# A change to a kernel

A Trainium2 kernel in Tile for eight cores. Each change is traced through the code before it is run; then its result is given, and at the end why.

## The inputs

From the reference program:

~~~python
D_MODEL = 1024
BATCH = 1
SEQ = 256
DEPTH = 2
GRID_W = 64
HEAD_DIM = 64
ATTN_HEADS = 8
ATTN_KV_HEADS = 2
ATTN_WIDTH = ATTN_HEADS * HEAD_DIM
KV_WIDTH = ATTN_KV_HEADS * HEAD_DIM
HY_HEADS = 4
HY_WIDTH = HY_HEADS * HEAD_DIM
HY_ORDER = 2
FN_GROUPS = 4
FN_WIDTH = FN_GROUPS * HEAD_DIM
D_MIX = ATTN_WIDTH + HY_WIDTH + FN_WIDTH
HY_PROJ = (HY_ORDER + 1) * HY_WIDTH
IN_COLS = ATTN_WIDTH + 2 * KV_WIDTH + HY_PROJ + FN_WIDTH
Q_BLOCK = 128
ROPE_THETA = 10000.0
SHORT_CONV = 3
HY_BANDS = 8
HY_POS_FEATS = 1 + 2 * HY_BANDS
HY_FILTER_WIDTH = 64
HY_FILTERS = HY_ORDER * 2 * HY_WIDTH
HY_FAST_DECAY_PCT = 0.3
HY_SLOW_DECAY_PCT = 1.5
HY_DECAY_TARGET = 1e-2
PEER_KEYS = 128
PEER_EXPERTS = PEER_KEYS * PEER_KEYS
PEER_HEADS = 8
PEER_DK = 256
PEER_TOPK = 16
PEER_TOKEN_BLOCK = 128
EPS = 1e-6
kernel_name = 'hybrid_attn_hyena_fnet_peer_encoder'
~~~

The reference program's inputs, by name, type and shape, before any split over the cores:

~~~text
x: bfloat16 [1, 256, 1024]
norm1_g: bfloat16 [2, 1024]
w_in: bfloat16 [2, 1024, 1792]
q_norm_g: bfloat16 [2, 64]
k_norm_g: bfloat16 [2, 64]
hy_conv_w: bfloat16 [2, 3, 768]
hy_conv_b: bfloat16 [2, 768]
hy_w1: bfloat16 [2, 17, 64]
hy_b1: bfloat16 [2, 64]
hy_freq1: bfloat16 [2, 64]
hy_w2: bfloat16 [2, 64, 64]
hy_b2: bfloat16 [2, 64]
hy_freq2: bfloat16 [2, 64]
hy_w3: bfloat16 [2, 64, 1024]
hy_bias: bfloat16 [2, 2, 256]
fn_w: bfloat16 [2, 4, 64, 64]
fn_b: bfloat16 [2, 256]
mix_norm_g: bfloat16 [2, 1024]
w_out: bfloat16 [2, 1024, 1024]
norm2_g: bfloat16 [2, 1024]
peer_w_query: bfloat16 [2, 1024, 2048]
peer_sub_keys: bfloat16 [2, 2, 8, 128, 128]
peer_u: bfloat16 [2, 16384, 1024]
peer_v: bfloat16 [2, 16384, 1024]
final_g: bfloat16 [1024]
~~~

## The kernel

This version passes the check below. Parts that the changes do not touch are left out, as marked.

~~~python
import math
import numpy as np
import ml_dtypes
import concourse.bass as bass
from concourse import mybir
from concourse.kernels.custom_comms.mesh import tile_mesh_allgather_device, tile_mesh_alltoall_device
BF = mybir.dt.bfloat16
F32 = mybir.dt.float32
U16 = mybir.dt.uint16
OP = mybir.AluOpType
AF = mybir.ActivationFunctionType
AX = mybir.AxisListType
G8 = [list(range(8))]
EPS = 1e-6
ALL = ("core_a", "core_b", "hbm")
def input_shard_spec():
    return {
        "peer_u": (None, ALL, None),
        "peer_v": (None, ALL, None),
        "w_out": (None, None, ALL),
        "peer_w_query": (None, None, ALL),
        "peer_sub_keys": (None, None, ALL, None, None),
        "fn_w": (None, ("core_a", "core_b"), None, "hbm"),
        "fn_b": (None, ALL),
        "hy_bias": (None, None, ALL),
    }
def consts():
# ... lines 28 to 45 left out
    iota = np.tile(np.arange(128)[None], (128, 1))
    gi = np.zeros((128, 4)); gi[:64, 0] = 1 / 512; gi[:64, 1] = 1 / 512; gi[64:96, 2] = 1 / 256; gi[96:, 3] = 1 / 256
    on = np.ones((128, 128))
# ... lines 49 to 52 left out
    col = np.tile(np.arange(64), 4).astype(np.float64)
# ... lines 54 to 67 left out
def kernel(tc, ins, outs):
    nc = tc.nc
    C = {k: nc.inline_tensor(v, name="cst_" + k) for k, v in consts().items()}
    pid = nc.sync.partition_id()
    pools = []
    def pool(name, bufs=1, **kw):
        p = tc.tile_pool(name=name, bufs=bufs, **kw)
        pools.append(p)
        return p.__enter__()
# ... lines 77 to 81 left out
    ps = pool("ps", space=bass.MemoryType.PSUM)
    cnt = [0]
    def acc(shape, dt=F32):
        cnt[0] += 1
        return ps.tile(shape, dt, tag="acc", bufs=4, name=f"acc{cnt[0]}")
    def trp(shape, dt=BF, tag="tr"):
        cnt[0] += 1
        return ps.tile(shape, dt, tag=tag, bufs=2, name=f"{tag}{cnt[0]}")
    def st(shape, dt, tag, bufs=1, p=None):
        cnt[0] += 1
        return (p or sp).tile(shape, dt, tag=tag, bufs=bufs, name=f"{tag}_{cnt[0]}")
    V, S, T, GP = nc.vector, nc.scalar, nc.tensor, nc.gpsimd
# ... lines 94 to 96 left out
    SLOW = dict(allow_slow_non_contiguous=True)
    W = [dict() for _ in range(2)]
# ... lines 99 to 104 left out
    mats = cp.tile([128, 900], BF, name="mats")
# ... lines 106 to 109 left out
    w1f = cp.tile([17, 2, 64], F32, name="w1f")
    w1 = cp.tile([17, 2, 64], BF, name="w1")
    dma2(out=w1[:], in_=ins["hy_w1"].rearrange("l k c -> k l c"))
    zt = cp.tile([17, 256], F32, name="zt")
    dma2(out=zt[:], in_=C["z"][:, :])
    bb = cp.tile([128, 4], BF, name="bb")
    for i, n in enumerate(("hy_b1", "hy_freq1", "hy_b2", "hy_freq2")):
        dma3(out=bb[:, i:i + 1], in_=ins[n].rearrange("l k -> (l k)").unsqueeze(1), **SLOW)
    w2 = cp.tile([128, 64], BF, name="w2")
    dma3(out=w2[:], in_=ins["hy_w2"].rearrange("l k c -> (l k) c"))
    w2f = cp.tile([128, 128], F32, name="w2f")
    GP.memset(w2f[:], 0.0)
    def wp_win(l):
        W[l]["win"] = wp.tile([128, 8, 352], BF, name=f"win{l}")
        return W[l]["win"]
    def load_win(l, q1, p1, q2, p2):
        w = W[l]
        wi = ins["w_in"][l].rearrange("(k p) c -> p k c", p=128)
        win = w.get("win") or wp_win(l)
        q1(out=win[:, :, 0:64], in_=wi[:, :, bass.ds(p1 * 64, 64)])
        q2(out=win[:, :, 64:128], in_=wi[:, :, bass.ds(512 + (p2 // 4) * 64, 64)])
        q1(out=win[:, :, 128:192], in_=wi[:, :, bass.ds(640 + (p1 // 4) * 64, 64)])
        for j in range(3):
            q, pp = ((q2, p2), (q1, p1), (q2, p2))[j]
            q(out=win[:, :, 192 + 32 * j:224 + 32 * j], in_=wi[:, :, bass.ds(768 + 256 * j + pp * 32, 32)])
        q1(out=win[:, :, 288:352], in_=wi[:, :, bass.ds(1536 + (p1 // 2) * 64, 64)])
    load_win(0, dma, pid, dma, pid)
    qkg = cp.tile([128, 2, 2, 64], BF, name="qkg")
    dma(out=qkg[:, :, 0], in_=ins["q_norm_g"][:, :].partition_broadcast(128))
    dma(out=qkg[:, :, 1], in_=ins["k_norm_g"][:, :].partition_broadcast(128))
    ropet = cp.tile([128, 256], F32, name="ropet")
    dma(out=ropet[:], in_=C["rope"][:, :])
    decay = cp.tile([128, 2, 32], F32, name="decay")
    dma(out=decay[:], in_=C["decay"][:, :, bass.ds(pid * 32, 32)])
    w3 = cp.tile([128, 4, 32], BF, name="w3")
    dma(out=w3[:], in_=ins["hy_w3"].rearrange("l k (o c) -> (l k) o c", o=4)[:, :, bass.ds(pid * 32, 32)])
    hb = cp.tile([128, 2, 64], BF, name="hb")
    dma(out=hb[:], in_=ins["hy_bias"].rearrange("l o c -> l (o c)").partition_broadcast(128))
    cw = cp.tile([128, 2, 3, 3, 32], BF, name="cw")
# ... lines 149 to 151 left out
    NU = 5
    OB = 2
    def load_u0(k):
        u = st([128, 2, 1024], BF, "u", NU, up)
        dma(out=u[:], in_=ins["peer_u"][0, 256 * k:256 * k + 256].rearrange("(i p) d -> p i d", p=128))
        W[0].setdefault("u", []).append(u)
    load_u0(0)
    dft = cp.tile([128, 3, 2, 2, 256], BF, name="dft")
    dma(out=dft[:].rearrange("p a b c f -> p (a b c f)"), in_=C["dft"][:, :])
    FW, IV, FL = dft[:, 0], dft[:, 1], dft[:, 2]
    load_u0(1)
    xo = cp.tile([128, 2, 128], BF, name="xo")
    dma(out=xo[:], in_=x_in[:, bass.ds(pid * 128, 128)].rearrange("(t p) d -> p t d", p=128))
    cb = cp.tile([1, 2, 3, 32], BF, name="cb")
    dma(out=cb[:], in_=ins["hy_conv_b"].rearrange("l (a c) -> l a c", a=3)[:, :, bass.ds(pid * 32, 32)].unsqueeze(0))
    dd = cp.tile([64, 128], BF, name="dd")
    dma3(out=dd[:], in_=C["dd"][:, :])
    fnw = cp.tile([64, 2, 32], BF, name="fnw")
    dma3(out=fnw[:], in_=ins["fn_w"].rearrange("l o k c -> k (l o) c"))
    colb = cp.tile([128, 4], BF, name="colb")
# ... lines 172 to 177 left out
    col = cp.tile([128, 4], F32, name="col")
    grow = cp.tile([128, 4, 128], BF, name="grow")
# ... lines 180 to 182 left out
    sel = cp.tile([128, 16], BF, name="sel")
    dma(out=sel[:], in_=C["mats"][:, bass.ds(pid * 16, 16)])
    def load_mid(l):
        w = W[l]
        wo = ins["w_out"][l]
        w["wout"] = wt = wp.tile([128, 8, 128], BF, name=f"wout{l}")
        dma(out=wt[0:64], in_=wo[0:512].rearrange("(s p) c -> p s c", p=64))
        dma(out=wt[64:96], in_=wo[512:768].rearrange("(s p) c -> p s c", p=32))
        dma(out=wt[96:128], in_=wo[768:1024].rearrange("(s p) c -> p s c", p=32))
        w["wq"] = wq = st([128, 8, 256], BF, "wq")
        dma(out=wq[:], in_=ins["peer_w_query"][l].rearrange("(k p) c -> p k c", p=128))
        w["keys"] = kt = wp.tile([128, 2, 128], BF, name=f"keys{l}")
        dma(out=kt[:], in_=ins["peer_sub_keys"][l, :, 0].rearrange("a k d -> k a d"))
    turn = [0]
    class Exchange:
        def __init__(self, *outs):
            turn[0] ^= 1
            self.cm = tc.collective(replica_groups=G8, shared_outs=list(outs), sems=len(outs), stream="ab"[turn[0]])
            self.cc = self.cm.__enter__()
            self.sems = list(self.cc.sems)
            self.left = len(outs)
        def send(self, out, src, wait=True, **kw):
            sem = self.sems.pop(0)
            self.cc.remote_dma_broadcast_einops(out, src, remote_sem=sem, **kw)
            w = lambda: self.cc.wait_inc(sem, 16, acquire=[out])
            return w() if wait else w
        def gather(self, out, src, pat="R p f -> S p R f", wait=True):
            return self.send(out, src, wait, repeat=pat)
        def swap(self, out, src):
            self.send(out, src, rearrange="R P S F -> S P R F")
        def close(self):
            self.cm.__exit__(None, None, None)
    def hold(dst, src):
        GP.tensor_copy(dst, src)
    def load_u(l, ks, after=None):
        W[l].setdefault("u", [])
        for k in ks:
            u = st([128, 2, 1024], BF, "u", NU, up)
            if after is not None:
                hold(u[0:1, 0, 0:1], after)
            dma(out=u[:], in_=ins["peer_u"][l, 256 * k:256 * k + 256].rearrange("(i p) d -> p i d", p=128))
            W[l]["u"].append(u)
    def load_v(l, ks, after=None):
        W[l].setdefault("v", [])
        for k in ks:
            v = st([128, 4, 1024], BF, "v", 4, vp)
            if after is not None:
                hold(v[0:1, 0, 0:1], after)
            dma(out=v[:], in_=ins["peer_v"][l, 512 * k:512 * k + 512].rearrange("(i p) d -> p i d", p=128))
            W[l]["v"].append(v)
    nhalf = cp.tile([128, 16], F32, name="nhalf")
    GP.memset(nhalf[:], -0.5)
    def rsq(dst, src, n):
        GP.tensor_tensor(dst, src, nhalf[:, 0:n], OP.pow)
    def prep_small():
        tcs = cp.tile([128, 2, 2, 4, 64], F32, name="tcs")
        g4 = qkg[:].rearrange("p l q d -> p (l q) d")
        sw = qkg[:].rearrange("p l q (a h i) -> p (l q) a h i", a=2, h=2)
        for t in range(2):
            co = ropet[:, 64 * t:64 * t + 64]
            si = ropet[:, 128 + 64 * t:128 + 64 * t + 64]
            GP.tensor_tensor(tcs[:, t, 0], g4, co.unsqueeze(1).to_broadcast([128, 4, 64]), OP.mult)
            so = tcs[:, t, 1].rearrange("p q (a h i) -> p q a h i", a=2, h=2)
            sv = si.rearrange("p (a h i) -> p a h i", a=2, h=2)
            for h in range(2):
                GP.tensor_tensor(so[:, :, :, h], sw[:, :, :, 1 - h], sv[:, :, h].unsqueeze(1).to_broadcast([128, 4, 2, 16]), OP.mult)
        return tcs
    def prep_cd():
        a = trp([64, 2, 2, 32], F32, "uu")
        for l in range(2):
            for i in range(2):
                T.matmul(a[:, l, i], dd[:, 64 * i:64 * i + 64], fnw[:, l], start=True, stop=True)
        cdw = cp.tile([64, 2, 64], BF, name="cdw")
        V.tensor_copy(cdw[:], a[:].rearrange("p l a c -> p l (a c)"))
        return cdw
    spec = {}
    def prep_filter():
        GP.tensor_copy(w1f[:], w1[:])
        for l in range(2):
            GP.tensor_copy(w2f[64 * l:64 * l + 64, 64 * l:64 * l + 64], w2[64 * l:64 * l + 64, :])
        bbf = st([128, 4], F32, "bbf")
        GP.tensor_copy(bbf[:], bb[:])
        GP.tensor_scalar(bbf[:, 1:2], bbf[:, 1:2], 0.5 / math.pi, None, OP.mult)
        GP.tensor_scalar(bbf[:, 3:4], bbf[:, 3:4], 0.5 / math.pi, None, OP.mult)
        def sine(out, pre, b, f):
            u = st([128, 256], F32, "hs", 2)
            V.tensor_scalar(u[:], pre, bbf[:, b:b + 1], bbf[:, f:f + 1], OP.add, OP.mult)
            k = st([128, 256], F32, "hs", 2)
            V.tensor_scalar(k[:], u[:], 12582912.0, 12582912.0, OP.add, OP.subtract)
            V.tensor_tensor(u[:], u[:], k[:], OP.subtract)
            S.activation(out, u[:], AF.Sin, scale=6.283185)
# ... lines 274 to 278 left out
        h2 = st([128, 256], BF, "h2")
        a = trp([128, 256], F32, "uu"); T.matmul(a[:], w2f[:], h1[:], start=True, stop=True)
        yield
        sine(h2[:], a[:], 2, 3)
        yield
        h3 = st([128, 2, 2, 2, 2, 32], F32, "sco")
        a3 = [trp([128, 2, 4, 32], F32, "uu") for _ in range(2)]
        for t in range(2):
            for l in range(2):
                T.matmul(a3[l][:, t].rearrange("p o c -> p (o c)"), h2[64 * l:64 * l + 64, 128 * t:128 * t + 128],
                         w3[64 * l:64 * l + 64].rearrange("k o c -> k (o c)"), start=True, stop=True)
        for t in range(2):
            for l in range(2):
                V.tensor_tensor(h3[:, t, l].rearrange("p a b c -> p (a b) c"), a3[l][:, t],
                                decay[:, t].unsqueeze(1).to_broadcast([128, 4, 32]), OP.mult)
        sq = st([128, 2, 256], BF, "rk")
        S.activation(sq[:], h3[:].rearrange("p t l a b c -> p t (l a b c)"), AF.Square)
        GP.memset(h3[0:1, 0, :, :, 1], 0.0)
        pd = st([128, 2, 2, 4, 32], BF, "qs", 2)
        yield
        for t in range(2):
            h = h3[:, t].rearrange("p l a b c -> p (l a) b c")
            GP.tensor_tensor(pd[:, t, 0], h[:, :, 0], h[:, :, 1], OP.add)
            GP.tensor_tensor(pd[:, t, 1], h[:, :, 0], h[:, :, 1], OP.subtract)
        sqd = st([128, 2, 4, 32], BF, "sqd")
        s5 = sq[:].rearrange("p t (a b c) -> p t a b c", b=2, c=32)
        for t in range(2):
            V.tensor_tensor(sqd[:, t], s5[:, t, :, 0], s5[:, t, :, 1], OP.add)
        a = trp([128, 1], F32, "uu")
        for t in range(2):
            T.matmul(a[:], sqd[:, t].rearrange("p a c -> p (a c)"), ones[:, 0:1], start=t == 0, stop=t == 1)
        n2 = st([128, 1], F32, "n2")
        V.tensor_scalar(n2[:], a[:], EPS, None, OP.add)
        r1 = st([128, 1], F32, "r1")
        rsq(r1[:], n2[:], 1)
        a = trp([128, 2, 2, 128], F32, "uu")
        for fc in range(2):
            for cs in range(2):
                for t in range(2):
                    T.matmul(a[:, fc, cs], FW[:, t, cs, 128 * fc:128 * fc + 128],
                             pd[:, t, cs].rearrange("p o c -> p (o c)"), start=t == 0, stop=t == 1)
        yield
        kk = cp.tile([128, 2, 2, 2, 2, 32], F32, name="kk")
        nk = cp.tile([128, 2, 2, 2, 2, 32], F32, name="nk")
        eye32 = st([128, 128], F32, "eye32")
        GP.tensor_copy(eye32[:], ident)
        rnb = st([128, 128], F32, "rnb")
        V.tensor_copy(rnb[:], r1[:].to_broadcast([128, 128]))
        b = trp([128, 128], F32, "uu")
        T.matmul(b[:], rnb[:], eye32[:], start=True, stop=True)
        rn = st([128, 128], F32, "rn")
        S.copy(rn[:], b[:])
        k4 = kk[:].rearrange("p f s l o c -> p (f s) (l o c)")
        V.tensor_tensor(k4, a[:].rearrange("p f s c -> p (f s) c"), rn[:].unsqueeze(1).to_broadcast([128, 4, 128]), OP.mult)
        kf = kk[:].rearrange("p f s l o c -> p f s (l o c)")
        nf = nk[:].rearrange("p f s l o c -> p f s (l o c)")
        V.tensor_tensor(kf[:, :, 0], kf[:, :, 0], hb[:].rearrange("p l c -> p (l c)").unsqueeze(1).to_broadcast([128, 2, 128]), OP.add)
        S.copy(nf[:, :, 0], kf[:, :, 1])
        V.tensor_scalar(nf[:, :, 1], kf[:, :, 1], -1.0, None, OP.mult)
        spec.update(kk=kk, nk=nk)
        yield
    bg = [iter(())]
    cd = []
    def step():
        next(bg[0], None)
    def prep_k(l):
        kT = st([128, 2, 128], BF, "kT")
        tr = trp([128, 2, 128])
        for p in range(2):
            T.transpose(tr[:, p], W[l]["keys"][:, p], ident)
        S.copy(kT[:], tr[:])
        W[l]["kT"] = kT
    def prep_u(l):
# ... lines 352 to 354 left out
        for c in range(8):
            ut = st([128, 8, 2, 128], BF, f"ut{c}", 1, up)
            w["ut"].append(ut)
            u = w["u"][c]
            for k4 in range(2):
                deep = fst["deep"]
                tr = trp([128, 4, 2, 128], BF) if deep == "tr" else acc([128, 4, 2, 128], BF) if deep and n % 2 else trp([128, 4, 2, 128], BF, "uu")
                for kk in range(4):
                    k = 4 * k4 + kk
                    for i in range(2):
                        T.transpose(tr[:, kk, i], u[:, i, 128 * k:128 * k + 128], ident)
                (V.tensor_copy if n % 2 and not act_only[0] else S.copy)(ut[:, 4 * k4:4 * k4 + 4], tr[:])
                n += 1
                yield n
    filler = [iter(())]
    act_only = [False]
    fst = dict(n=0, deep=False)
    def fill(n, deep=False):
        for _ in range(n):
            fst["deep"] = deep
            if next(filler[0], None) is not None:
                fst["n"] += 1
    def need(n):
        fill(max(0, n - fst["n"]))
    def warm(n, tag="uu"):
        a = trp([128, 512], F32, tag)
        for _ in range(n):
            T.matmul(a[:], ident, dft[:, 0].rearrange("p a b f -> p (a b f)")[:, 0:512], start=True, stop=True)
    def xtile():
        t32 = st([128, 8, 65], F32, "xT", 2)
        return t32, t32[:].bitcast(BF)
    def first_x():
        junk = st([128, 1024], BF, "oj", OB)
        ss, xT = [], []
        xg = st([128, 2, 1024], BF, "mg")
        for t in range(2):
# ... lines 391 to 405 left out
        return xT, [xo[:, 0], xo[:, 1]], ss
    def rms_of(ss, eng=None):
        s = st([128, 1], F32, "ms", 2)
        (eng or V).tensor_scalar(s[:], ss, 1.0 / 1024, EPS, OP.mult, OP.add)
        r = st([128, 1], F32, "r", 2)
        rsq(r[:], s[:], 1)
        return s, r
    def got_rms(x):
        ss = st([128, 1], F32, "ss", 2)
        V.reduce_sum(ss[:], x[:, :, 128:130].bitcast(F32).rearrange("p r s -> p s r"), axis=AX.X)
        return ss
    class Send:
        def __init__(self, g, rows=False):
            self.g, self.rows = g, rows
            self.o32, self.yg = {}, {}
        def put(self, t, y):
            o = self.o32[t] = st([128, 65], F32, "ob", 2)
            b = o[:].bitcast(BF)[:, 0:128]
            if not self.rows:
                self.yg[t] = st([128, 128], BF, "yg", 2)
                b = self.yg[t][:]
            V.tensor_tensor(b, y, self.g, OP.mult)
            junk = st([128, 128], BF, "sqj")
            S.activation(junk[:], y, AF.Square, accum_out=o[:, 64:65])
        def go(self, t, ex, x):
            if not self.rows:
                tr = trp([128, 128])
                T.transpose(tr[:], self.yg[t][:], ident)
                V.tensor_copy(self.o32[t][:].bitcast(BF)[:, 0:128], tr[:])
            ex.gather(x[0][:], self.o32[t][:])
            return x[1]
    def mixer(l, xT, own, ss):
# ... lines 438 to 453 left out
        def proj_f():
            for t in range(2):
                for k in range(8):
                    T.matmul(pf[:, 128 * t:128 * t + 128], win[:, k, 288:352], xT[t][:, k, 0:128], start=k == 0, stop=k == 7)
# ... lines 458 to 461 left out
        for t in range(2):
# ... lines 463 to 470 left out
            V.reduce_sum(s4[:], sq[:], axis=AX.X)
            V.scalar_tensor_tensor(s4[:], s4[:], 1.0 / 64, e2[t][:].to_broadcast([128, 2]), OP.mult, OP.add)
            r4 = st([128, 2], F32, "r4", 2)
            rsq(r4[:], s4[:], 2)
# ... lines 475 to 477 left out
            for h in range(2):
                V.tensor_tensor(mh[:, :, h], qh[:, :, 1 - h], ts[:, :, h], OP.mult)
            V.tensor_tensor(m1[:], m1[:], m2[:], OP.add)
            if l == 0:
                if t:
                    act_only[0] = True
                    fill(2, "tr")
                    act_only[0] = False
                step()
                if t == 0:
                    proj_f()
                    cd.append(prep_cd())
            def norm(t=t, m1=m1, r4=r4):
                b = st([128, 2, 64], BF, "rq", 2)
                V.tensor_tensor(b[:], m1[:], r4[:].unsqueeze(2).to_broadcast([128, 2, 64]), OP.mult)
                rq.append(b)
            norms.append(norm)
        for t in range(2):
            norms[t]()
        for t in range(2):
            u = st([128, 3, 96], BF, "uw", 2)
            V.scalar_tensor_tensor(u[:], pa[t][:, 192:288].unsqueeze(1).to_broadcast([128, 3, 96]), r[t][:],
                                   cw[:, l].rearrange("p j a c -> p j (a c)"), OP.mult, OP.mult)
            uw.append(u)
        pfs = st([64, 256], BF, "pfs")
        S.copy(pfs[:], pf[:])
        mix = st([128, 256], BF, "mix")
        sqm = st([128, 256], BF, "sqm")
        if l:
            act_only[0] = True
            fill(1)
            act_only[0] = False
        tr = trp([64, 2, 256])
        for t in range(2):
            for a in range(2):
                T.transpose(tr[:, a, 128 * t:128 * t + 128], rq[t][:, a], ident)
        qkT = st([64, 2, 256], BF, "qkT")
        S.copy(qkT[:], tr[:])
        if l == 0:
            step()
        else:
            warm(1)
        sc = acc([128, 2, 256])
        for t in range(2):
            T.matmul(sc[:, t], qkT[:, 0, 128 * t:128 * t + 128], qkT[:, 1], start=True, stop=True)
        y = acc([128, 2, 96])
        for t in range(2):
            ops = [(sh0, uw[t][:, 0]), (ident, uw[t][:, 1]), (sh2, uw[t][:, 2]),
                   (ed0, uw[0][:, 0]) if t else (ed2, uw[1][:, 2]),
                   (ones[0:1, :], cb[:, l].rearrange("o a c -> o (a c)"))]
            for i, (a, b) in enumerate(ops):
                T.matmul(y[:, t], a, b, start=i == 0, stop=i == 4)
        hv = st([128, 2, 96], BF, "hv")
        S.copy(hv[:], y[:])
        def hy_spec(zin, o):
            uf = acc([128, 2, 2, 32])
            for cs in range(2):
                for fc in range(2):
                    for t in range(2):
                        T.matmul(uf[:, cs, fc], FW[:, t, cs, 128 * fc:128 * fc + 128], zin[:, t], start=t == 0, stop=t == 1)
            p1 = st([128, 2, 2, 32], BF, "p1")
            p2 = st([128, 2, 2, 32], BF, "p2")
            V.tensor_tensor(p1[:], uf[:], kk[:, :, 0, l, o].unsqueeze(1).to_broadcast([128, 2, 2, 32]), OP.mult)
            V.tensor_tensor(p2[:], uf[:], nk[:, :, :, l, o].rearrange("p f s c -> p s f c"), OP.mult)
            return p1, p2
        fv = trp([128, 2, 64], F32)
        for t in range(2):
            T.matmul(fv[:, t], pfs[:, 128 * t:128 * t + 128], cd[0][:, l], start=True, stop=True)
        fvs = st([128, 2, 64], BF, "fvs")
        for t in range(2):
# ... lines 548 to 550 left out
        z = st([128, 2], F32, "z")
        V.reduce_max(mx[:], sc[:], axis=AX.X)
        V.tensor_scalar(mx[:], mx[:], -0.125, None, OP.mult)
        for t in range(2):
            S.activation(pe[t][:], sc[:, t], AF.Exp, bias=mx[:, t:t + 1], scale=0.125, accum_out=z[:, t:t + 1])
        kk, nk = spec["kk"], spec["nk"]
        p1, p2 = hy_spec(hv[:, :, 0:32], 0)
        tr = trp([32, 256])
        for t in range(2):
            T.transpose(tr[:, 128 * t:128 * t + 128], hv[:, t, 64:96], ident)
        x2T = st([96, 256], BF, "x2T")
        x2g = st([96, 256], BF, "x2g")
        S.copy(x2T[64:96], tr[:])
        fo = trp([128, 256], F32, "uu")
        n = 0
        for t in range(2):
            for cs in range(2):
                T.matmul(fo[96:128], fvs[:, t, 32 * cs:32 * cs + 32], FL[:, t, cs], start=n == 0, stop=n == 3, tile_position=(0, 96))
                n += 1
        yo = acc([128, 2, 32])
        for t in range(2):
            n = 0
            for fc in range(2):
                for cs in range(2):
                    for src in (p1[:, cs, fc], p2[:, 1 - cs, fc]):
                        T.matmul(yo[:, t], IV[:, fc, cs, 128 * t:128 * t + 128], src, start=n == 0, stop=n == 7)
                        n += 1
        z1 = st([128, 2, 32], BF, "z1")
        V.tensor_tensor(z1[:], yo[:], hv[:, :, 32:64], OP.mult)
        warm(1)
        V.reciprocal(z[:], z[:])
        for t in range(2):
            V.tensor_scalar(pe[t][:], pe[t][:], z[:, t:t + 1], None, OP.mult)
        p1, p2 = hy_spec(z1[:], 1)
        warm(1)
        pT = []
        for t in range(2):
            tr = trp([128, 2, 128])
            for k in range(2):
                T.transpose(tr[:, k], pe[t][:, 128 * k:128 * k + 128], ident)
            b = st([128, 2, 128], BF, "pT", 2)
            S.copy(b[:], tr[:])
            pT.append(b)
        yo = acc([128, 256])
        n = 0
        for fc in range(2):
            for cs in range(2):
                for src in (p1[:, cs, fc], p2[:, 1 - cs, fc]):
                    T.matmul(yo[64:96], src, IV[:, fc, cs], start=n == 0, stop=n == 7, tile_position=(0, 64))
                    n += 1
        ao = acc([64, 2, 128])
        for t in range(2):
            for k in range(2):
                T.matmul(ao[:, t], vv[:, k], pT[t][:, k], start=k == 0, stop=k == 1)
        if l == 0:
            V.tensor_copy(col[:], colb[:])
        V.tensor_scalar(x2g[64:96], x2T[64:96], col[64:96, l:l + 1], None, OP.mult)
        V.tensor_scalar(mix[96:128], fo[96:128], col[96:128, 2 + l:3 + l], col[96:128, l:l + 1], OP.add, OP.mult)
        S.activation(sqm[96:128], fo[96:128], AF.Square, bias=col[96:128, 2 + l:3 + l])
        S.activation(mix[0:64], ao[:].rearrange("p t c -> p (t c)"), AF.Copy, scale=col[0:64, l:l + 1])
        S.activation(sqm[0:64], ao[:].rearrange("p t c -> p (t c)"), AF.Square)
        V.tensor_tensor(mix[64:96], yo[64:96], x2g[64:96], OP.mult)
        mu = st([96, 256], F32, "hs", 2)
        V.tensor_tensor(mu[64:96], yo[64:96], x2T[64:96], OP.mult)
        S.activation(sqm[64:96], mu[64:96], AF.Square)
        warm(2)
        a = acc([128, 2, 4])
        for t in range(2):
            T.matmul(a[:, t], sqm[:, 128 * t:128 * t + 128], gind, start=True, stop=True)
        gs = st([128, 8], F32, "gs")
        V.tensor_copy(gs[:], a[:].rearrange("p t g -> p (t g)"))
        mg = st([128, 8, 256], BF, "mg")
        gsr = st([128, 8, 8], F32, "gsr")
        x1 = [xtile() for _ in range(2)]
        ex = Exchange(mg[:], gsr[:], x1[0][0][:], x1[1][0][:])
        w0 = ex.gather(mg[:], mix[:], wait=False)
        w1 = ex.gather(gsr[:], gs[:], wait=False)
        w0()
        w1()
        if l == 0:
            V.tensor_copy(iox[:], iota.unsqueeze(2).to_broadcast([128, 128, 8]))
        prep_k(l)
        act_only[0] = True
        fill(3, True)
        loads(l, 0, mg[0:1, 0, 0:1])
        s8 = st([128, 8], F32, "s8")
        V.reduce_sum(s8[:], gsr[:].rearrange("p r s -> p s r"), axis=AX.X)
        rb, Rt, ms, y1 = [], [], [], []
        for t in range(2):
            b = st([128, 4], F32, "r8", 2)
            V.tensor_scalar(b[:], s8[:, 4 * t:4 * t + 4], EPS, None, OP.add)
            rsq(b[:], b[:], 4)
            rb.append(b)
        out = Send(grow[:, l])
        def rows_r(t):
            b = st([128, 4, 32], BF, "rb", 2)
            V.tensor_copy(b[:], rb[t][:].unsqueeze(2).to_broadcast([128, 4, 32]))
            a = trp([128, 128], F32)
            T.matmul(a[:], b[:].rearrange("p g c -> p (g c)"), ident, start=True, stop=True)
            b = st([128, 128], BF, "Rt", 2)
            S.copy(b[:], a[:])
            Rt.append(b)
        def scale(t):
            m = st([128, 8, 128], BF, "oj", OB)
            V.tensor_tensor(m[:], mg[:, :, 128 * t:128 * t + 128], Rt[t][:].unsqueeze(1).to_broadcast([128, 8, 128]), OP.mult)
            ms.append(m)
        def w_out(t):
            a = acc([128, 128])
            for k in range(8):
                T.matmul(a[:], ms[t][:, k], w["wout"][:, k], start=k == 0, stop=k == 7)
            y1.append(a)
        def resid(t):
            b = st([128, 128], F32, "own", 4)
            V.tensor_tensor(b[:], y1[t][:], own[t], OP.add)
            y1[t] = b
        x1T = []
# ... lines 667 to 685 left out
    def peer(l, xT, own):
        w = W[l]
        sc, hT, r, aq, qs, Rs = [], [], [], [], [], []
# ... lines 689 to 693 left out
        def query(t):
            _, q = rms_of(got_rms(xT[t])[:])
            r.append(q)
            a = acc([128, 2, 128])
            for p in range(2):
                for k in range(8):
                    T.matmul(a[:, p], w["wq"][:, k, 128 * p:128 * p + 128], xT[t][:, k, 0:128], start=k == 0, stop=k == 7)
            b = st([128, 2, 2, 128], BF, "qs", 2)
            S.copy(b[:, 0], a[:])
            qs.append(b)
            aq.append(a)
        def row(t):
            rbb = st([128, 128], BF, "rbb", 2)
            GP.tensor_copy(rbb[:], r[t][:].to_broadcast([128, 128]))
            a = trp([128, 128], F32)
            T.matmul(a[:], rbb[:], ident, start=True, stop=True)
            b = st([128, 128], BF, "R", 2)
            S.copy(b[:], a[:])
            Rs.append(b)
        def low(t):
            V.tensor_tensor(qs[t][:, 1], aq[t][:], qs[t][:, 0], OP.subtract)
        def scores(t):
            a = acc([128, 2, 128])
            for p in range(2):
                for h in range(2):
                    T.matmul(a[:, p], qs[t][:, h, p], w["kT"][:, p], start=h == 0, stop=h == 1)
            sc.append(a)
        def scaled(t, eng):
            b = st([128, 8, 128], BF, "hTt", 2)
            eng.tensor_tensor(b[:], xT[t][:, :, 0:128], Rs[t][:].unsqueeze(1).to_broadcast([128, 8, 128]), OP.mult)
            hT.append(b)
        act_only[0] = True
        query(0)
        query(1)
# ... lines 728 to 732 left out
        for p in range(2):
            V.max(v16[:, 0, p, 0:8], sc[0][:, p])
        row(1)
        scaled(0, V)
        scaled(1, GP)
        gas = [[st([128, 4, 128], BF, f"ga{t}{i4}") for i4 in range(4)] for t in range(2)]
        half = {}
        def pre(t, i4, part=None):
            need(4 * i4 + 4)
            a = half[0] if part == 1 else acc([128, 4, 128])
            half[0] = a
            for ii in (range(4) if part is None else range(2 * part, 2 * part + 2)):
                for k in range(8):
                    T.matmul(a[:, ii], w["ut"][2 * i4 + ii // 2][:, k, ii % 2], hT[t][:, k], start=k == 0, stop=k == 7)
            if part != 0:
                S.activation(gas[t][i4][:], a[:], AF.Gelu)
        for i4 in range(3):
            pre(0, i4)
        tp = [(t, p) for t in range(2) for p in range(2)]
        for t in range(2):
            if t:
                for p in range(2):
                    V.max(v16[:, t, p, 0:8], sc[t][:, p])
            for p in range(2):
                V.match_replace(s2[:, t, p], v16[:, t, p, 0:8], sc[t][:, p], -3e38)
            for p in range(2):
                V.max(v16[:, t, p, 8:16], s2[:, t, p])
            for p in range(2):
                V.max_index(i16[:, t, p, 0:8], v16[:, t, p, 0:8], sc[t][:, p])
        cd = st([128, 2, 88], F32, "cand")
        for a0, na, nb, o in ((0, 2, 16, 0), (2, 6, 8, 32), (8, 8, 1, 80)):
            V.tensor_tensor(cd[:, :, o:o + na * nb].rearrange("p t (a b) -> p t a b", a=na),
                            v16[:, :, 0, a0:a0 + na].unsqueeze(3).to_broadcast([128, 2, na, nb]),
                            v16[:, :, 1, 0:nb].unsqueeze(2).to_broadcast([128, 2, na, nb]), OP.add)
        for t, p in tp[0:1]:
            V.max_index(i16[:, t, p, 8:16], v16[:, t, p, 8:16], s2[:, t, p])
# ... lines 769 to 781 left out
        ge = st([128, 2, 16], F32, "ge")
        gz = st([128, 2], F32, "gz")
        q2, sh, a1, b1, o2 = [st([128, 2, 16], U16, n) for n in ("q2", "sh", "a1", "b1", "o2")]
        abf = st([128, 2, 2, 16], BF, "abf")
        V.tensor_tensor(ge[:], bv[:], bv[:, :, 0:1].to_broadcast([128, 2, 16]), OP.subtract)
        for t in range(2):
            V.max_index(bp[:, t, 8:16], bv[:, t, 8:16], cd[:, t])
        for t in range(2):
            V.tensor_tensor(ge[:, t], ge[:, t], r[t][:].to_broadcast([128, 16]), OP.mult)
        S.activation(ge[:], ge[:], AF.Tanh, scale=0.5)
        gd = st([128, 2, 16], F32, "gd")
        GP.tensor_scalar(gd[:], ge[:], -1.0, 1.0, OP.mult, OP.add)
        pre(0, 3)
        pre(1, 0)
        pre(1, 1, 0)
        V.tensor_scalar(q2[:], bp[:], 80, 3, OP.is_lt, OP.mult)
        V.tensor_scalar(o2[:], bp[:], 80, 35, OP.is_ge, OP.mult)
        V.scalar_tensor_tensor(sh[:], bp[:], 32.0, q2[:], OP.is_lt, OP.add)
        V.scalar_tensor_tensor(o2[:], bp[:], 32.0, o2[:], OP.is_ge, OP.add)
        V.tensor_tensor(a1[:], bp[:], sh[:], OP.logical_shift_right)
        for t, p in tp[3:4]:
            V.max_index(i16[:, t, p, 8:16], v16[:, t, p, 8:16], s2[:, t, p])
        V.tensor_tensor(b1[:], a1[:], sh[:], OP.logical_shift_left)
        V.scalar_tensor_tensor(abf[:, :, 0], o2[:], -2.0, a1[:], OP.mult, OP.add)
        V.tensor_tensor(abf[:, :, 1], bp[:], b1[:], OP.subtract)
        i16f = st([128, 4, 16], BF, "i16f")
        V.tensor_copy(i16f[:], i16[:].rearrange("p t a k -> p (t a) k"))
        eq = st([128, 64, 16], BF, "eq")
        V.tensor_tensor(eq[:], iota[:, 0:16].unsqueeze(1).to_broadcast([128, 64, 16]),
                        abf[:].rearrange("p t a k -> p (t a k)").unsqueeze(2).to_broadcast([128, 64, 16]), OP.is_equal)
        eq4 = eq[:].rearrange("p (g k) a -> p g k a", g=4)
        V.tensor_tensor(eq4, eq4, i16f[:].unsqueeze(2).to_broadcast([128, 4, 16, 16]), OP.mult)
        V.reciprocal(gd[:], gd[:])
        V.scalar_tensor_tensor(ge[:], ge[:], 1.0, gd[:], OP.add, OP.mult)
        for n in (8, 4, 2):
            V.tensor_tensor(eq[:, :, 0:n], eq[:, :, 0:n], eq[:, :, n:2 * n], OP.add)
        e2v = eq[:].rearrange("p (t g) a -> p t g a", t=2)
        V.tensor_tensor(pk[:, :, 0:2].rearrange("p t a k -> p t (a k)"), e2v[:, :, :, 0], e2v[:, :, :, 1], OP.add)
        V.reduce_sum(gz[:], ge[:], axis=AX.X)
        V.reciprocal(gz[:], gz[:])
        V.tensor_tensor(pk[:, :, 2], ge[:], gz[:].unsqueeze(2).to_broadcast([128, 2, 16]), OP.mult)
        rk = st([128, 6, 8, 16], BF, "rk")
        gts = [st([128, 8, 16, 16], BF, "gt", 2) for _ in range(2)]
        ex = Exchange(rk[:], *[g[:].rearrange("p s i t -> p s (i t)") for g in gts])
        ex.gather(rk[:], pk[:].rearrange("p t q k -> p (t q) k"), "R p q k -> S p q R k")
        loads(l, 2, rk[0:1, 0, 0, 0:1])
        a = acc([128, 3, 32])
        for q in range(3):
            for t in range(2):
                T.matmul(a[:, q, 16 * t:16 * t + 16], rk[:, 3 * t + q].rearrange("p r k -> p (r k)"), sel[:], start=True, stop=True)
        ijg = st([128, 3, 32], BF, "ijg")
        V.tensor_copy(ijg[:], a[:])
        act_only[0] = False
        pre(1, 1, 1)
        pre(1, 2, 0)
        stgs = [st([128, 128, 16], BF, "stg", 2) for _ in range(2)]
        oi, oj = {}, {}
        bc = lambda q, c: ijg[:, q, 8 * c:8 * c + 8].unsqueeze(1).to_broadcast([128, 128, 8])
        def hot_i(c, eng):
            oi[c] = st([128, 128, 8], BF, "oi", OB)
            V.tensor_tensor(oi[c][:], iox[:], bc(0, c), OP.is_equal)
            eng.tensor_tensor(oi[c][:], oi[c][:], bc(2, c), OP.mult)
        def hot_j(c):
            oj[c] = st([128, 128, 8], BF, "oj", OB)
            V.tensor_tensor(oj[c][:], iox[:], bc(1, c), OP.is_equal)
        def gates(c):
            for b in range(2):
                a = trp([128, 4, 128], F32, ("tr", "uu")[b])
                for q in range(4):
                    T.matmul(a[:, q], oj[c][:, :, 4 * b + q], oi[c][:, :, 4 * b + q], start=True, stop=True)
                o = 8 * (c % 2) + 4 * b
                (V.tensor_copy if b and c < 2 else S.copy)(stgs[c // 2][:, :, o:o + 4].rearrange("p e t -> p t e"), a[:])
        def swap(h):
            ex.swap(gts[h][:].rearrange("p s i t -> p s (i t)"), stgs[h][:].rearrange("p (s i) t -> p s (i t)", s=8))
        def weigh(h, i4):
            v = gas[h][i4][:].rearrange("p i (s t) -> p i s t", s=8)
            V.tensor_tensor(v, v, gts[h][:, :, 4 * i4:4 * i4 + 4].rearrange("p s i t -> p i s t"), OP.mult)
        hot_i(1, GP)
        hot_i(0, V)
        hot_j(0)
        hot_j(1)
        pre(1, 2, 1)
        gates(0)
        gates(1)
        swap(0)
        hot_i(3, GP)
        hot_i(2, V)
        hot_j(2)
        hot_j(3)
        pre(1, 3)
        S.activation(dume[:], gas[1][3][0:1, 3, 0:1], AF.Exp)
        gates(2)
        gates(3)
        swap(1)
        ex.close()
        weigh(0, 0)
        weigh(0, 1)
        vb = [acc([128, 512]) for _ in range(4)]
        def vmm(h, d, i):
            T.matmul(vb[2 * h + d][:], gas[h][i // 4][:, i % 4], w["v"][i // 4][:, i % 4, 512 * d:512 * d + 512],
                     start=i == 0, stop=i == 15)
        for i in range(4):
# ... lines 884 to 888 left out
        for i in range(4, 16):
            for d in range(2):
                vmm(0, d, i)
        for i4 in range(4):
            weigh(1, i4)
        osts = [st([128, 8, 128], BF, "oj", OB) for _ in range(2)]
        for d in range(2):
            (V.tensor_copy if d else S.copy)(osts[0][:, 4 * d:4 * d + 4], vb[d][:].rearrange("p (s d) -> p s d", s=4))
        orc = [st([128, 8, 128], BF, "oi", OB) for _ in range(2)]
        xs = [xtile() for _ in range(2)]
# ... lines 899 to 904 left out
        for d in range(2):
            for i in range(12, 16):
                vmm(1, d, i)
            src = vb[2 + d][:].rearrange("p (s d) -> p s d", s=4)
            S.copy(osts[1][:, 4 * d:4 * d + 2], src[:, 0:2])
            V.tensor_copy(osts[1][:, 4 * d + 2:4 * d + 4], src[:, 2:4])
        ex.swap(orc[1][:], osts[1][:])
        y2 = []
        out = Send(grow[:, 2]) if l == 0 else Send(grow[:, 3], True)
        for t in range(2):
            a = acc([128, 128])
            for k in range(8):
                T.matmul(a[:], ident, orc[t][:, k], start=k == 0, stop=k == 7)
            b = st([128, 128], F32, "own", 4)
            V.tensor_tensor(b[:], a[:], own[t], OP.add)
            y2.append(b[:])
            out.put(t, b[:])
# ... lines 922 to 924 left out
            if l == 0:
                if t == 0:
                    filler[0] = prep_u(1)
                    fst["n"] = 0
                    fill(3, True)
            else:
                warm(1)
        return y2, xs
    def loads(l, at, g):
        if l == 0:
            if at == 0:
                load_u(0, range(5, 7), g)
            elif at == 1:
                load_u(0, range(7, 8), g)
                load_v(0, range(2), g)
            elif at == 2:
                load_v(0, range(2, 4), g)
            elif at == 4:
                hold(wp_win(1)[0:1, 0, 0:1], g)
                load_win(1, dma, pid, dma, pid)
                load_mid(1)
                load_u(1, range(2), g)
            elif at == 5:
                load_u(1, range(2, NU), g)
        else:
            if at == 0:
                load_v(1, range(2, 3), g)
            elif at == 1:
                load_v(1, range(3, 4), g)
    order = tc.manual_schedule(engines={T.engine, V.engine, S.engine, nc.sync.engine})
    order.__enter__()
    dume = st([1, 1], F32, "dume")
    V.memset(dume[:], 0.0)
    S.activation(dume[:], dume[:], AF.Sin)
    bg[0] = prep_filter()
    xT, own, ss = first_x()
    a = trp([128, 512], F32, "uu")
    for _ in range(3):
        T.matmul(a[:], ident, mats[:, 0:512], start=True, stop=True)
    step()
    step()
    S.activation(dume[:], dume[:], AF.Exp)
    tcs = prep_small()
    load_mid(0)
    for k in range(2, 5):
        load_u0(k)
    filler[0] = prep_u(0)
    iox = cp.tile([128, 128, 8], BF, name="iox")
    x1T, own = mixer(0, xT, own, ss)
    own, xT = peer(0, x1T, own)
    load_u(1, range(NU, 8), xT[1][0:1, 0, 0:1])
    load_v(1, range(2), xT[1][0:1, 0, 0:1])
    x1T, own = mixer(1, xT, own, None)
    _, fin = peer(1, x1T, own)
    for t in range(2):
        _, q = rms_of(got_rms(fin[t])[:])
        ot = st([128, 8, 128], BF, "hTt", 2)
        V.tensor_scalar(ot[:], fin[t][:, :, 0:128], q[:], None, OP.mult)
        (dma2 if t else dma)(out=outs[0][0, 128 * t:128 * t + 128], in_=ot[:].rearrange("p r d -> p (r d)"))
    order.__exit__(None, None, None)
    for p in reversed(pools):
        p.__exit__(None, None, None)
~~~

## The check

Each version is built for the chip and then run in the instruction-level simulator with its race detector on. The run must end, and the outputs must be finite and agree with the reference within bounds. A version can fail by a data race, a semaphore race, a deadlock, NaN or inf, wrong values, a read of memory that it has not written, or a refusal by the build. The simulator fills memory that was never written with NaN and refuses most reads of bytes that still belong to an earlier tile. Tile gives a tile its slot at its first write; tiles of one tag take their slots in the order in which the code first writes them, while other ready work may be reordered; a deadlock over slots is found when the kernel is built.

## Change 1, to the kernel above

~~~diff
--- before.py
+++ after.py
@@ -212,14 +212,14 @@
             self.send(out, src, rearrange="R P S F -> S P R F")
         def close(self):
             self.cm.__exit__(None, None, None)
-    def hold(dst, src):
-        GP.tensor_copy(dst, src)
-    def load_u(l, ks, after=None):
+    def hold(dst, src, eng=None):
+        (eng or GP).tensor_copy(dst, src)
+    def load_u(l, ks, after=None, eng=None):
         W[l].setdefault("u", [])
         for k in ks:
             u = st([128, 2, 1024], BF, "u", NU, up)
             if after is not None:
-                hold(u[0:1, 0, 0:1], after)
+                hold(u[0:1, 0, 0:1], after, eng)
             dma(out=u[:], in_=ins["peer_u"][l, 256 * k:256 * k + 256].rearrange("(i p) d -> p i d", p=128))
             W[l]["u"].append(u)
     def load_v(l, ks, after=None):
@@ -328,14 +328,17 @@
         T.matmul(b[:], rnb[:], eye32[:], start=True, stop=True)
         rn = st([128, 128], F32, "rn")
         S.copy(rn[:], b[:])
-        k4 = kk[:].rearrange("p f s l o c -> p (f s) (l o c)")
-        V.tensor_tensor(k4, a[:].rearrange("p f s c -> p (f s) c"), rn[:].unsqueeze(1).to_broadcast([128, 4, 128]), OP.mult)
-        kf = kk[:].rearrange("p f s l o c -> p f s (l o c)")
-        nf = nk[:].rearrange("p f s l o c -> p f s (l o c)")
-        V.tensor_tensor(kf[:, :, 0], kf[:, :, 0], hb[:].rearrange("p l c -> p (l c)").unsqueeze(1).to_broadcast([128, 2, 128]), OP.add)
-        S.copy(nf[:, :, 0], kf[:, :, 1])
-        V.tensor_scalar(nf[:, :, 1], kf[:, :, 1], -1.0, None, OP.mult)
-        spec.update(kk=kk, nk=nk)
+        a4 = a[:].rearrange("p f s (l c) -> p (f s) l c", l=2)
+        for l in range(2):
+            k4 = kk[:, :, :, l].rearrange("p f s o c -> p (f s) (o c)")
+            V.tensor_tensor(k4, a4[:, :, l], rn[:, 64 * l:64 * l + 64].unsqueeze(1).to_broadcast([128, 4, 64]), OP.mult)
+            kf = kk[:, :, :, l].rearrange("p f s o c -> p f s (o c)")
+            nf = nk[:, :, :, l].rearrange("p f s o c -> p f s (o c)")
+            V.tensor_tensor(kf[:, :, 0], kf[:, :, 0], hb[:, l].unsqueeze(1).to_broadcast([128, 2, 64]), OP.add)
+            S.copy(nf[:, :, 0], kf[:, :, 1])
+            V.tensor_scalar(nf[:, :, 1], kf[:, :, 1], -1.0, None, OP.mult)
+            spec.update(kk=kk, nk=nk)
+            yield
         yield
     bg = [iter(())]
     cd = []
@@ -515,11 +518,6 @@
         S.copy(qkT[:], tr[:])
         if l == 0:
             step()
-        else:
-            warm(1)
-        sc = acc([128, 2, 256])
-        for t in range(2):
-            T.matmul(sc[:, t], qkT[:, 0, 128 * t:128 * t + 128], qkT[:, 1], start=True, stop=True)
         y = acc([128, 2, 96])
         for t in range(2):
             ops = [(sh0, uw[t][:, 0]), (ident, uw[t][:, 1]), (sh2, uw[t][:, 2]),
@@ -527,6 +525,9 @@
                    (ones[0:1, :], cb[:, l].rearrange("o a c -> o (a c)"))]
             for i, (a, b) in enumerate(ops):
                 T.matmul(y[:, t], a, b, start=i == 0, stop=i == 4)
+        sc = acc([128, 2, 256])
+        for t in range(2):
+            T.matmul(sc[:, t], qkT[:, 0, 128 * t:128 * t + 128], qkT[:, 1], start=True, stop=True)
         hv = st([128, 2, 96], BF, "hv")
         S.copy(hv[:], y[:])
         def hy_spec(zin, o):
@@ -628,6 +629,7 @@
         w0()
         w1()
         if l == 0:
+            step()
             V.tensor_copy(iox[:], iota.unsqueeze(2).to_broadcast([128, 128, 8]))
         prep_k(l)
         act_only[0] = True
@@ -746,8 +748,12 @@
                     T.matmul(a[:, ii], w["ut"][2 * i4 + ii // 2][:, k, ii % 2], hT[t][:, k], start=k == 0, stop=k == 7)
             if part != 0:
                 S.activation(gas[t][i4][:], a[:], AF.Gelu)
-        for i4 in range(3):
-            pre(0, i4)
+        pre(0, 0)
+        fill(1)
+        for t, i4 in ((0, 1), (1, 0)):
+            for part in range(2):
+                pre(t, i4, part)
+                fill(1)
         tp = [(t, p) for t in range(2) for p in range(2)]
         for t in range(2):
             if t:
@@ -791,9 +797,12 @@
         S.activation(ge[:], ge[:], AF.Tanh, scale=0.5)
         gd = st([128, 2, 16], F32, "gd")
         GP.tensor_scalar(gd[:], ge[:], -1.0, 1.0, OP.mult, OP.add)
+        for part in range(2):
+            pre(1, 1, part)
+            fill(2)
+        pre(0, 2)
         pre(0, 3)
-        pre(1, 0)
-        pre(1, 1, 0)
+        pre(1, 2, 0)
         V.tensor_scalar(q2[:], bp[:], 80, 3, OP.is_lt, OP.mult)
         V.tensor_scalar(o2[:], bp[:], 80, 35, OP.is_ge, OP.mult)
         V.scalar_tensor_tensor(sh[:], bp[:], 32.0, q2[:], OP.is_lt, OP.add)
@@ -832,8 +841,7 @@
         ijg = st([128, 3, 32], BF, "ijg")
         V.tensor_copy(ijg[:], a[:])
         act_only[0] = False
-        pre(1, 1, 1)
-        pre(1, 2, 0)
+        pre(1, 2, 1)
         stgs = [st([128, 128, 16], BF, "stg", 2) for _ in range(2)]
         oi, oj = {}, {}
         bc = lambda q, c: ijg[:, q, 8 * c:8 * c + 8].unsqueeze(1).to_broadcast([128, 128, 8])
@@ -860,7 +868,7 @@
         hot_i(0, V)
         hot_j(0)
         hot_j(1)
-        pre(1, 2, 1)
+        pre(1, 3, 0)
         gates(0)
         gates(1)
         swap(0)
@@ -868,7 +876,7 @@
         hot_i(2, V)
         hot_j(2)
         hot_j(3)
-        pre(1, 3)
+        pre(1, 3, 1)
         S.activation(dume[:], gas[1][3][0:1, 3, 0:1], AF.Exp)
         gates(2)
         gates(3)
@@ -945,12 +953,12 @@
                 load_mid(1)
                 load_u(1, range(2), g)
             elif at == 5:
-                load_u(1, range(2, NU), g)
+                load_u(1, range(2, 4), g, V)
         else:
             if at == 0:
-                load_v(1, range(2, 3), g)
+                load_v(1, range(1, 2), g)
             elif at == 1:
-                load_v(1, range(3, 4), g)
+                load_v(1, range(2, 4), g)
     order = tc.manual_schedule(engines={T.engine, V.engine, S.engine, nc.sync.engine})
     order.__enter__()
     dume = st([1, 1], F32, "dume")
@@ -972,8 +980,8 @@
     iox = cp.tile([128, 128, 8], BF, name="iox")
     x1T, own = mixer(0, xT, own, ss)
     own, xT = peer(0, x1T, own)
-    load_u(1, range(NU, 8), xT[1][0:1, 0, 0:1])
-    load_v(1, range(2), xT[1][0:1, 0, 0:1])
+    load_u(1, range(4, 8), xT[1][0:1, 0, 0:1])
+    load_v(1, range(1), xT[1][0:1, 0, 0:1])
     x1T, own = mixer(1, xT, own, None)
     _, fin = peer(1, x1T, own)
     for t in range(2):
~~~

### Trace

1. Hunks in diff order.
   - `hold` and `load_u` gain `eng`, tag "u" (NU = 5 slots).
   - The `prep_filter` tail splits kk/nk work over `l`, with a `yield` inside the loop. It touches PSUM tile `a` (tag "uu", bufs=2), `rn`, `hb`, `kk`, `nk`.
   - Mixer: `warm(1)` for layer 1 goes, and `sc` moves after `y` (tag "acc", 4 slots).
   - Mixer: a `step()` is added after the gathers when `l == 0`.
   - Peer: `pre` calls are reordered, with `fill` calls between them (tags "acc", "uu", "ut").
   - `loads`: layer 1's u and v ranges move, and u2, u3 are held on V.
   - Top level: u4..7 and v0 are loaded after peer 0.

2. `hold` on V: `(eng or GP).tensor_copy(dst, src)` copies one bf16 element into `u[0:1, 0, 0:1]`, SBUF to SBUF, which VectorE may do. The DMA that follows overwrites the element, and Tile orders that write after the copy. Layer 1's u0 and u1 come at point 4, u2 and u3 at point 5. Layer 0's tiles were all transposed earlier, so four of five slots suffice. The calls to `loads(0, 4, …)` and `loads(0, 5, …)` are in left-out lines.

3. Remaining u and v loads: `load_u(1, range(4, 8), …)` gives u4 the fifth slot. u5, u6 and u7 follow the release of u0, u1 and u2 by `prep_u(1)`. The old code waited for those same three releases. The v tiles come in the order 0, then 1, then 2 and 3, so the list index `w["v"][i // 4]` still matches. All four fit the four slots.

4. The new views: `a[:]` is [128, 2, 2, 128]. `a4` is [128, 4, 2, 64], and `a4[:, :, l]` is [128, 4, 64]. `kk[:, :, :, l]` is [128, 2, 2, 2, 32], which becomes [128, 4, 64]. `rn[:, 64 * l:64 * l + 64]` broadcasts to the same shape. `hb[:, l]` is [128, 64], broadcast to [128, 2, 64]. The column order is (l o c) as before. V reads one PSUM input and one SBUF input, which is legal.

5. Where does each part of `prep_filter` run? The printed yields end these segments: the h2 matmul; `sine(h2…)`; the filter memset and `pd` allocation; the FW matmuls into `a`; the kk work. The printed steps are two before `prep_small`, one in each trip of the mixer loop, and one after `qkT`, five in all. Lines 274 to 278 and parts of `first_x` and the mixer are left out, so an extra yield or step may sit there. On the printed lines the fourth step ends after the FW matmuls, and the step after `qkT` begins the kk work. `kk, nk = spec["kk"], spec["nk"]` also forces the first kk part to run no later than that step.

6. With the new `yield`, the step after `qkT` does `l = 0` and `spec.update`, then stops. The `l = 1` part runs at the next step, the added one after `w1()`. Are the values in time? Mixer 0 reads only `kk[:, :, 0, 0, o]` and its nk counterpart. Mixer 1 runs after the added step, so kk for l = 1 is written before its first read. The values close.

7. What stays alive between those two steps? `a` was written by the FW matmuls as `a = trp([128, 2, 2, 128], F32, "uu")`. Its last reader is now the `l = 1` multiply `V.tensor_tensor(k4, a4[:, :, l], …)` after the gathers. It therefore keeps one of the two "uu" slots through the rest of mixer 0. The other slot holds `b`, which becomes free after `S.copy(rn[:], b[:])`.

8. Next "uu" users in mixer 0: `fo = trp([128, 256], F32, "uu")` takes the slot that `b` left. `fv` and the `tr` tiles use tag "tr", and `sc`, `y`, `uf` and `yo` use "acc". After `z1` comes `warm(1)`, whose body is `a = trp([128, 512], F32, tag)` with tag "uu". At that moment "uu" holds the filter's `a` and `fo`, both with readers still to come. The warm tile needs a third slot, and `bufs=2` gives none.

9. Can either slot come free before the warm matmul? `fo` is read by `V.tensor_scalar(mix[96:128], fo[96:128], …)` and `S.activation(sqm[96:128], fo[96:128], …)`, both much later. V's program first has `p1, p2 = hy_spec(z1[:], 1)`, whose multiplies read `uf`. T writes that `uf` after `warm(1)`. S likewise has the `pT` copies first, and their transposes also come after the warm matmul on T.

10. Could the scheduler move around this? `tc.manual_schedule(engines={T.engine, V.engine, S.engine, …})` holds T, V and S to code order. T cannot pass the warm matmul, so `uf` for order 1 is never written and V never reaches its read of `fo`. The filter's `a` is worse placed: in V's code order its last read stands behind V's reader of `fo` and V's writes of `mix`. The cycle is: warm tile waits for `fo` or `a`; both wait for V; V waits for T; T waits behind the warm tile.

11. Did the old code have this cycle? There one segment read all of `a`, so both slots were free before `fo`. `fo` and one warm tile then filled two slots, and each later warm tile reused the slot of the last. The count 2 fitted exactly, and the longer life of `a` adds the third tile.

12. The remaining places. Moving `sc` after `y` changes the first-write order of two "acc" tiles, but both remain live together as before, and `hv` releases `y`. The pieces `pre(1, 2, 0)` and `pre(1, 2, 1)` bracket only the selector `a` in "acc". `pre(1, 3, 0)` and `pre(1, 3, 1)` bracket `gates`, which uses "tr" and "uu". Each `half[0]` is consumed before the next part 0. `need` forces the transposes that each `pre` reads. Every `gas[t][i4]` is still written once, before `weigh`.

13. Weighing: shapes, ut order and the u and v slots close. The "uu" slots do not, on every schedule consistent with the printed step count. The one doubt is a left-out step that would place the `l = 1` part at the `qkT` step; the added `step()` after the gathers suggests otherwise. The forecast is a slot deadlock found when the kernel is built, at the first `warm(1)` after `z1` in layer 0.

Verdict before the run: it deadlocks (chance of passing: 17 in 100).

### Result

The version deadlocked.

~~~text
concourse.bass_interp.DeadlockException: Deadlock detected!
Tile uu93_525 (needed by I-526, InstMatmult from kernel.py::385) is waiting for a slot of tag 'uu' of pool 'ps' (bufs=2); all of that tag's slots are held by uu61_410, uu90_501.
If the tiles on a line above must be live at the same time, raise bufs= for their tag or give some of them another tag.
Core 0, ins I-531, InstMatmult from kernel.py::538 deadlocked waiting for instruction I-526, InstMatmult from kernel.py::385 to start in instruction I-531
Core 0, ins I-532, InstMatmult from kernel.py::538 deadlocked waiting for instruction I-531, InstMatmult from kernel.py::538 to start in instruction I-532
Core 0, ins I-533, InstMatmult from kernel.py::538 deadlocked waiting for instruction I-532, InstMatmult from kernel.py::538 to start in instruction I-533
Core 0, ins I-536, InstMatmult from kernel.py::538 deadlocked waiting for instruction I-535, InstMatmult from kernels/tile_own_6
~~~

## Why change 1 failed

Another version passed the same check. Against the failing version:

~~~diff
--- before.py
+++ after.py
@@ -578,12 +578,12 @@
                         n += 1
         z1 = st([128, 2, 32], BF, "z1")
         V.tensor_tensor(z1[:], yo[:], hv[:, :, 32:64], OP.mult)
-        warm(1)
+        warm(1, "tr")
         V.reciprocal(z[:], z[:])
         for t in range(2):
             V.tensor_scalar(pe[t][:], pe[t][:], z[:, t:t + 1], None, OP.mult)
         p1, p2 = hy_spec(z1[:], 1)
-        warm(1)
+        warm(1, "tr")
         pT = []
         for t in range(2):
             tr = trp([128, 2, 128])
@@ -605,6 +605,7 @@
                 T.matmul(ao[:, t], vv[:, k], pT[t][:, k], start=k == 0, stop=k == 1)
         if l == 0:
             V.tensor_copy(col[:], colb[:])
+            step()
         V.tensor_scalar(x2g[64:96], x2T[64:96], col[64:96, l:l + 1], None, OP.mult)
         V.tensor_scalar(mix[96:128], fo[96:128], col[96:128, 2 + l:3 + l], col[96:128, l:l + 1], OP.add, OP.mult)
         S.activation(sqm[96:128], fo[96:128], AF.Square, bias=col[96:128, 2 + l:3 + l])
@@ -629,7 +630,6 @@
         w0()
         w1()
         if l == 0:
-            step()
             V.tensor_copy(iox[:], iota.unsqueeze(2).to_broadcast([128, 128, 8]))
         prep_k(l)
         act_only[0] = True
~~~

The new `yield` inside `for l in range(2)` cuts the kk work in two. The filter's `a = trp([128, 2, 2, 128], F32, "uu")` is last read by the `l = 1` multiply, which now runs at the added `step()` after `w1()`. It so holds one of two "uu" slots until that step, late in mixer 0, and `fo` holds the other until its mix and sqm readers. `warm(1)` after `z1` wants a third. The message agrees: I-526, the warm matmul, waits for uu93_525 while uu61_410 and uu90_501 hold the slots. The counter in the names fits: `fo` takes 90, `yo` and `z1` take 91 and 92, and the warm tile takes 93. uu61 is the filter's `a`, the only other "uu" tile with a reader still to come.

Under `manual_schedule` T keeps code order, so the second `hy_spec` matmuls (I-531 and on) queue behind the warm matmul. V must multiply their `uf` before it reaches the readers of `fo`, or the `l = 1` multiply. Nothing moves. The code gives the order and `bufs=2` the count.

In the kernel before the change one segment read all of `a` before `fo`, so two slots sufficed.

Hunk 1 moves both warm tiles to "tr", whose earlier tiles are read before; this breaks the cycle. Hunks 2 and 3 move the `step()` ahead of `fo`'s readers, so `a` is released sooner; alone they come after the warm calls and would not help. This is a cure: the third tile leaves the tag. Hunk 1 alone: not run.

On a chip. The build stops while the instructions are being ordered, so no program exists and nothing reaches a chip.

The trace in hindsight. The forecast was right. Steps 7 to 10 decided it: `a` outliving `fo`, two slots, a third tile at `warm(1)`, and T held to code order. Step 7 goes too far with "through the rest of mixer 0": the added `step()` lies inside mixer 0 and its multiply is the last read of `a`, which is still long after the warm matmul. Step 5 rested on left-out lines (274 to 278 and parts of `first_x` and `mixer`) for the count of steps; the result settles that doubt in its favour, since "uu" is held by two tiles when the warm matmul needs a slot, and the blocked matmuls after it are those of `hy_spec`. The closing doubt of step 13, whether a left-out step might run the `l = 1` part at the `qkT` step, closes the same way. No second fault was named.

To carry over. When a `yield` is put inside a generator segment that reads a PSUM tile, find the last read of that tile at its new place and, at each first write of its tag before that read, count the tiles still held against `bufs`. Under a fixed engine order, check too whether the engine that must free a slot waits behind the tile that wants it.
